# A change to a kernel

A Trainium2 kernel in raw Bass. Each change is traced through the code before it is run; then its result is given, and at the end why.

## The inputs

From the reference program:

~~~python
D_MODEL = 1024
BATCH = 1
SEQ = 256
DEPTH = 1
HEAD_DIM = 64
Q_BLOCK = 128
EPS = 1e-6
NEG = -1e30
FORCE_SCORE = 1e4
SB_HEADS = 8
SB_W = SB_HEADS * HEAD_DIM
NSA_HEADS = 8
NSA_GROUPS = 2
NSA_HPG = NSA_HEADS // NSA_GROUPS
NSA_W = NSA_HEADS * HEAD_DIM
NSA_KV_W = NSA_GROUPS * HEAD_DIM
CMP_LEN = 32
CMP_STRIDE = 16
SEL_BLOCK = 64
SEL_TOPN = 4
WINDOW = 256
HGRN_HEADS = 4
HGRN_DK = 128
HGRN_DV = 128
HGRN_K_W = HGRN_HEADS * HGRN_DK
HGRN_V_W = HGRN_HEADS * HGRN_DV
HGRN_CHUNK = 64
N_BRANCH = 3
IN_SPLITS = (SB_W, SB_W, SB_W, NSA_W, 6 * NSA_KV_W, 3 * NSA_HEADS, HGRN_K_W, HGRN_K_W, HGRN_V_W, HGRN_V_W, N_BRANCH * D_MODEL)
IN_WIDTH = sum(IN_SPLITS)
PEER_HEADS = 8
PEER_NKEYS = 128
PEER_EXPERTS = PEER_NKEYS * PEER_NKEYS
PEER_TOPK = 16
PEER_QDIM = 128
PEER_TOK_CHUNK = 128
DEPTH_2 = 2
N_A_LAYERS = DEPTH_2 // 2
N_B_LAYERS = DEPTH_2 - N_A_LAYERS
D_FF = 256 * ((8 * D_MODEL // 3 + 255) // 256)
CONV_WIDTH = 3
N_HEADS = D_MODEL // (2 * HEAD_DIM)
def setup_inputs(seed=0):
    out = dict(first_inputs(seed))
    for name, value in second_inputs(seed + 1).items():
        if name != "x":
            out[name + "_2"] = value
    return out
def setup_inputs(seed=0):
    import zlib
    import numpy as np
    out = dict(_drawn_inputs(seed))
    spreads = {}
    factors = {'norm_mix': 3.025,
     'norm_ffn': 15.169,
     'hgrn_norm': 6.316,
     'g_kv_2': 3.285,
     'g_subln_2': 50.901,
     'nsa_cmp_pe': 5.588}
    for name, (base, spread) in spreads.items():
        noise = np.random.default_rng([zlib.crc32(name.encode()), seed]).standard_normal(out[name].shape)
        drawn = base * np.exp(spread * noise) if base else spread * noise
        out[name] = jnp.asarray(drawn.astype(out[name].dtype))
    for name, factor in factors.items():
        out[name] = (out[name] * factor).astype(out[name].dtype)
    return out
~~~

## The kernel

This version passes the check below. Parts that the changes do not touch are left out, as marked.

~~~python
from contextlib import ExitStack
import concourse.bass as bass
import concourse.mybir as mybir
import numpy as np
F32, F32R = mybir.dt.float32, mybir.dt.float32r
U32 = mybir.dt.uint32
ALU = mybir.AluOpType
ACT = mybir.ActivationFunctionType
AX = mybir.AxisListType
P = 128
T, D = 256, 1024
TT = T // P
KD = D // P
HD = 64
# ... lines 15 to 18 left out
PAIRS = SB_W // P
# ... lines 20 to 25 left out
HG_HEADS = 4
# ... lines 27 to 30 left out
PANEL = 2048
PC = 256
SLOTS = 3
PE_HEADS, PE_K, PE_KEYS = 8, 16, 128
GROUP = 4
GROUPS = PE_K // GROUP
ROW = 2 * D
DIAGS = 8
LAMBDA_INIT = 0.8 - 0.6 * float(np.exp(-0.3))
DIFF_HEADS = 8
# ... lines 41 to 43 left out
def plan_panels():
    plan = []
    def add(name, count, pieces=1, words=PANEL, banks=(0, 1), spare=0):
        for j in range(count):
            b = banks[j % len(banks)] if banks else None
            plan.append((name, pieces, words, b, (b is not None) + spare))
    add("sb", 6)
    add("nsa_q", 2, pieces=4)
    add("nsa_kv", 3)
    add("nsa_gate", 1, words=KD * N_GATES, banks=(1,))
    add("hg", 8, banks=(1,))
# ... lines 55 to 62 stand in the diff
            add(name, 2)
            add(name, 1, banks=())
        add(name, 1, banks=())
    ffn("ffn0")
# ... lines 67 to 79 left out
PLAN = plan_panels()
NP = len(PLAN)
FIRST = {}
for _p, _e in enumerate(PLAN):
    FIRST.setdefault(_e[0], _p)
BANK = [e[3] for e in PLAN]
WORDS = [e[2] for e in PLAN]
# ... lines 87 to 98 stand in the diff
GAIN = {n: KD * j for n, j in (("f0", 0), ("conv", 2), ("f1", 4), ("f2", 6), ("attn", 8), ("f3", 10))}
CMP_AT = KD * 12
GAIN.update(mix=P, peer=P + KD, kv=P + 2 * KD)
TAPS = P + 3 * KD
GAIN["diff"] = TAPS + CONV_W * KD
KEYS_AT = GAIN["diff"] + 1
assert CMP_AT + CMP_LEN == P
NORMS = [("mix", 2, 1 / D, 1.0), ("hg", 8, 1 / 128, 1.0), ("peer", 2, 1 / D, 1.0), ("final", 2, 1 / D, 1.0),
# ... lines 107 to 109 left out
         ("pa", 2, 1 / D, 1.0), ("f3", 2, 1 / D, 1.0), ("p3", 2, 1 / D, 0.5)]
NIDX = {n: k for k, (n, *_) in enumerate(NORMS)}
HEAD_NORMS = ("hg", "diff")
POSTS = [("p0", "conv"), ("pc", "f1"), ("p1", "kv"), ("p2", "attn"), ("pa", "f3"), ("p3", None)]
# ... lines 114 to 120 stand in the diff
SPREAD = ["hg", "peer", "final", "p0", "pc", "p1", "p2", "pa", "p3"]
X_AT = {n: TT * (2 + HALVES * k) for n, k in POST_AT.items()}
GAINS_AT = {n: TT * (1 + HALVES * k) for n, k in POST_AT.items()}
SUM_STEPS = [1 if n in ("pc", "pa") else 3 for n, _ in POSTS]
# ... lines 125 to 130 left out
def build(nc, io):
    ctx = ExitStack()
    with ctx:
        place = {}
        def sb(name, shape, dt=F32):
            place[name] = -(-nc.sbuf_base // 32) * 32
            return ctx.enter_context(nc.sbuf_tensor(name, shape, dt))
        def over(name, shape, at, skip=0, dt=F32):
            return nc.alloc_sbuf_tensor_at(name, shape, dt, offset=place[at] + skip)
        def sem(name):
            return ctx.enter_context(nc.semaphore(name))
        raw = [sb(f"raw{s}", [P, PANEL]) for s in range(SLOTS)]
        hi = [sb(f"hi{s}", [P, PANEL], F32R) for s in range(SLOTS)]
        lo = [sb(f"lo{s}", [P, PANEL], F32R) for s in range(SLOTS)]
        x = sb("x", [P, TT, D])
        xn = sb("xn", [P, TT, D])
        xh = sb("xh", [P, KD, T], F32R)
        xl = sb("xl", [P, KD, T], F32R)
        oh = sb("oh", [P, 3, PAIRS, T], F32R)
        ol = sb("ol", [P, 3, PAIRS, T], F32R)
        ah = sb("ah", [P, 2, T], F32R)
        al = sb("al", [P, 2, T], F32R)
        ident = sb("ident", [P, P])
        cols = sb("cols", [P, KEYS_AT + PE_KEYS])
        rowbuf = sb("rowbuf", [P, 3, P])
        gb = sb("gb", [P, D])
        minus_half = sb("minus_half", [P, 16])
        slopes = sb("slopes", [P, 8])
        ss = sb("ss", [P, len(NORMS), 16])
        rstd = sb("rstd", [P, len(NORMS), 16])
# ... lines 161 to 218 left out
        a_m = [xn[:, t, :].rearrange("p (l t) -> p l t", l=LEVELS) for t in range(TT)]
        m_t = carve(KD, T, at=mixer_base - CMP_LEN * HD)
        m_tmp = [carve(4, T, at=nsa_base + 4 * T * half) for half in range(2)]
        top[0] = 0
# ... lines 223 to 233 stand in the diff
        pe_s = carve(2, PE_KEYS)
        pe_cand = carve(PE_K, PE_K)
# ... lines 236 to 245 left out
        pe_q = arena[:, 0:PE_HEADS * T].rearrange("p (h t) -> p h t", h=PE_HEADS)
# ... lines 247 to 274 left out
        PS = ctx.enter_context(nc.psum_tensor("ps", [P, 4, 512], F32))
        ACC = ctx.enter_context(nc.psum_tensor("acc", [P, 4, 512], F32))
        def bank(b):
            return PS[:, b, :] if b < 4 else ACC[:, b - 4, :]
# ... lines 279 to 287 left out
        raw_ready = [sem(f"raw_ready{s}") for s in range(SLOTS)]
        spread_loaded = sem("spread_loaded")
        hi_done, lo_done = sem("hi_done"), sem("lo_done")
        panel_used = sem("panel_used")
        evacuated = sem("evacuated")
# ... lines 293 to 296 left out
        tile_turned, tile_hi, tile_lo = ([sem(f"tile_{w}{t}") for t in range(TT)] for w in ("turned", "hi", "lo"))
# ... lines 298 to 300 left out
        sumsq = [sem(f"sumsq{t}") for t in range(TT)]
        rstd_ready = [sem(f"rstd_ready{t}") for t in range(TT)]
        rows_ready = [sem(f"rows_ready{t}") for t in range(TT)]
        hg_sq, df_sq = sem("hg_sq"), sem("df_sq")
        rstd_step = sem("rstd_step")
        turned, turned_hi, turned_lo = sem("turned"), sem("turned_hi"), sem("turned_lo")
        x_updated = sem("x_updated")
        dve_step = sem("dve_step")
        gain_used = sem("gain_used")
# ... lines 310 to 322 left out
        h_scored, h_masked, h_cross, h_out, h_o_ready = sem("h_scored"), sem("h_masked"), sem("h_cross"), sem("h_out"), sem("h_o_ready")
        h_zero = sem("h_zero")
# ... lines 325 to 330 stand in the diff
        best_ready, exp_done, gelu_done, act_ready = sem("best_ready"), sem("exp_done"), sem("gelu_done"), sem("act_ready")
        ff_hi, ff_lo = sem("ff_hi"), sem("ff_lo")
# ... lines 333 to 337 left out
        def wait(eng, s, value):
            if not isinstance(value, int) or value > 0:
                eng.wait_ge(s, value)
# ... lines 341 to 353 left out
        def rows_1024(w, c, n=PC):
            return w[:, c:c + n].rearrange("(k p) n -> p k n", p=P)
        block = ctx.enter_context(nc.Block())
        @block.sync
        def _(sp):
            sp.dma_start(x[:, :, :], io["x"][0].rearrange("(t p) d -> p t d", p=P)).then_inc(x_loaded, 16)
            def load(p, src, m=0, i=0):
                wait(sp, lo_done, p + m * i - (SLOTS - 1))
                k = src.shape[1]
                sp.dma_start(raw[p % SLOTS][:, 0:k * src.shape[2]].rearrange("p (k n) -> p k n", k=k), src)\
                    .then_inc(raw_ready[p % SLOTS], 16)
# ... lines 365 to 369 left out
            for j in range(2):
                wait(sp, lo_done, p - (SLOTS - 1))
                dst = raw[p % SLOTS][:, :].rearrange("p (k q d) -> p k q d", k=KD, q=4)
                for q in range(4):
                    h = 2 * j + q // 2 + 4 * (q % 2)
                    sp.dma_start(dst[:, :, q, :], w_in_cols(C_NQ + h * HD, HD)).then_inc(raw_ready[p % SLOTS], 16)
# ... lines 376 to 385 left out
            for b, name in enumerate(("w_branch_sb", "w_branch_nsa", "w_branch_hgrn")):
# ... lines 387 to 389 left out
                for half in range(2):
                    wait(sp, lo_done, p - (SLOTS - 1))
                    dst = raw[p % SLOTS][:, :].rearrange("p (i n) -> p i n", i=PAIRS)
                    w = io[name][0, :, half * 512:(half + 1) * 512]
                    for a in range(2):
                        src = (w.rearrange("(a i d) n -> a d i n", a=2, d=HD) if b == 1 else
# ... lines 396 to 405 stand in the diff
                else:
                    sp.wait_ge(v_used, UNITS * PE_K)
                sp.dma_start(spare_raw.rearrange("p (k n) -> p k n", k=KD), src).then_inc(spare_ready, 16)
            def load_ffn(f, s, following):
                l, k = f // 2, f % 2
                gate, up, down = (io[f"w_ffn_{n}_2"][l, k] for n in ("gate", "up", "down"))
                p0 = FIRST[f"ffn{f}"]
                def down_rows(i):
# ... lines 414 to 419 stand in the diff
                with sp.Fori(1, FF_STEPS) as i:
                    load(p0 + 1, column(gate, i), 3, i - 1)
                    load(p0 + 2, column(up, i), 3, i - 1)
                    load(p0 + 3, down_rows(i - 1), 3, i - 1)
# ... lines 424 to 459 left out
        def _(pool):
# ... lines 461 to 473 left out
            def norm_tile(name, t):
                k = NIDX[name]
                _, w, scale, factor = NORMS[k]
                c = slice(t * w // TT, (t + 1) * w // TT)
                m, rs = ss[:, k, c], rstd[:, k, c]
                pool.wait_ge(*{"hg": (hg_sq, TT * HG_HEADS), "diff": (df_sq, TT * DIFF_HEADS)}.get(name, (sumsq[t], SUMS[name])))
                if name in HALVED:
                    g.tensor_scalar(m, m, ss[:, k, TT + t:TT + t + 1], BIAS[name], ALU.add, ALU.add).then_inc(rstd_step, 1)
                else:
                    g.tensor_scalar(m, m, scale / factor ** 2, EPS / factor ** 2, ALU.mult, ALU.add).then_inc(rstd_step, 1)
                rstd_steps[0] += 1
                pool.wait_ge(rstd_step, rstd_steps[0])
                g.tensor_tensor(rs, m, minus_half[:, c], ALU.pow).then_inc(rstd_ready[t], 1)
            def norm(name):
                for t in range(TT):
                    norm_tile(name, t)
# ... lines 490 to 520 left out
            g.dma_start(gb[:, 0:HG_W], io["hgrn_norm"].partition_broadcast(P).rearrange("p a n -> p (a n)")).then_inc(spread_loaded, 16)
# ... lines 522 to 533 left out
            for name, _ in POSTS[1:]:
                gain_free[name] = (gain_used, GAINS_AT[name])
            def load_gain(name):
                pool.wait_ge(*gain_free[name])
# ... lines 538 to 549 stand in the diff
                    g.tensor_copy(idx_now[:, own], pe_idx[:, bass.ds(n * PE_K + r * GROUP, GROUP)]).then_inc(idx_copied, 1)
                    pool.wait_ge(idx_copied, 2 * (GROUPS * n + r) + 1)
                    g.tensor_tensor(pool_carrier, minus_half[:, 0:1], minus_half[:, 0:1], ALU.mult).then_inc(idx_copied, 1)
# ... lines 553 to 560 left out
                norm_tile("f0", t)
# ... lines 562 to 593 left out
        def _(act):
            def split(p, m=0, i=0):
                s = p % SLOTS
                act.wait_ge(raw_ready[s], along(LANDED, p, m, i))
                wait(act, panel_used, p + m * i - (SLOTS - 1))
                nc.scalar.activation(hi[s][:, 0:WORDS[p]], raw[s][:, 0:WORDS[p]], ACT.Copy).then_inc(hi_done, 1)
            def evac(p, out, func=ACT.Copy, scale=1.0, in_=None, m=0, i=0):
                act.wait_ge(panel_used, p + m * i + 1)
                nc.scalar.activation(out, bank(BANK[p]) if in_ is None else in_, func, scale=scale).then_inc(evacuated, 1)
# ... lines 603 to 613 left out
            def norm_rows(name):
                k = NIDX[name]
                wait(act, turned, XBASE[name])
                nc.scalar.activation(xn[:, 0, :], x[:, 0, :], ACT.Square, accum_out=ss[:, k, 0:1]).then_inc(sumsq[0], 1)
                act.wait_ge(rstd_ready[1], k + 1)
                nc.scalar.activation(xn[:, 1, :], x[:, 1, :], ACT.Copy, scale=rstd[:, k, 1:2]).then_inc(rows_ready[1], 1)
            def turn(name, out, gain):
                for b in range((SEND[name] - SBASE[name]) // 2):
                    act.wait_ge(turned, XBASE[name] + b + 1)
                    src = (PS if name == "diff" else ACC)[:, b, :].rearrange("p (k t) -> p k t", k=2)
                    if gain is None:
                        nc.scalar.activation(out[:, 2 * b:2 * b + 2, :], src, ACT.Copy).then_inc(turned_hi, 2)
                        continue
                    for j in range(2):
                        c = GAIN[gain] + (2 * b + j if gain != "diff" else 0)
                        nc.scalar.activation(out[:, 2 * b + j, :], src[:, j, :], ACT.Copy, scale=cols[:, c:c + 1])\
                            .then_inc(turned_hi, 1)
# ... lines 631 to 765 left out
            def hg_head(i):
# ... lines 767 to 775 left out
                for t in range(TT):
                    wait(act, hg_sq, TT * i - 1 + t)
                    nc.scalar.activation(hg_dump[:, t, :], bank(2)[:, t * P:(t + 1) * P], ACT.Square,
                                         accum_out=ss[:, NIDX["hg"], i + t * HG_HEADS:i + t * HG_HEADS + 1]).then_inc(hg_sq, 1)
                nc.scalar.activation(hg_o[:, :, i * P:(i + 1) * P], bank(2)[:, 0:2 * P].rearrange("p (t v) -> p t v", t=TT), ACT.Copy).then_inc(h_o_ready, 1)
# ... lines 781 to 784 left out
            for p in range(m0 + 4, FIRST["w_out"]):
                split(p + 2)
                if BANK[p] is not None:
                    gate_evac(p)
                if p == m0 + 2 * MERGE_STEP - 1:
                    turn("hg", oh[:, 2, :, :], None)
# ... lines 791 to 817 stand in the diff
                    act.wait_ge(u_used, PE_K * n + GROUP * (r + 1))
                    nc.scalar.activation(pe_gelu[:, own], pe_h[:, own], ACT.Gelu).then_inc(gelu_done, 1)
                    act.wait_ge(act_ready, GROUPS * n + r + 1)
# ... lines 821 to 827 stand in the diff
                weights(n)
                best_exp(n + 2)
            weights(UNITS - 2)
            weights(UNITS - 1)
            def turn_tile(name, t, out=xh):
                for g, ks in enumerate(TILE_KS):
                    if name in TURN_AT:
                        act.wait_ge(tile_turned[t], TURN_AT[name] + g + 1)
                    else:
                        act.wait_ge(tile_lo[t], TILE_AT[name] - KD + ks[-1] + 1)
                    for k in ks:
                        c = GAIN[name] + k
                        nc.scalar.activation(out[:, k, t * P:(t + 1) * P], turned_tile(t, k), ACT.Copy, scale=cols[:, c:c + 1]).then_inc(tile_hi[t], 1)
            def split_spare(s):
                act.wait_ge(spare_ready, 16 * (s + 1))
                wait(act, spare_used, s)
                nc.scalar.activation(spare_hi, spare_raw, ACT.Copy).then_inc(spare_hi_done, 1)
# ... lines 845 to 919 left out
                turn_tile("f0", t)
# ... lines 921 to 923 left out
            turn_tile("conv", 1)
# ... lines 925 to 950 left out
            turn_tile("f1", 1)
            ffn(1, SPARE["kv"])
            post("p1", down_sums("p1", 1), out=kvh)
            turn_tile("kv", 1, kvh)
# ... lines 955 to 981 left out
            turn_tile("attn", 1)
# ... lines 983 to 1026 left out
            turn_tile("f3", 1)
# ... lines 1028 to 1030 left out
        def _(dve):
# ... lines 1032 to 1037 left out
            def split(p, m=0, i=0):
                s = p % SLOTS
                dve.wait_ge(hi_done, p + m * i + 1)
                v.tensor_tensor(lo[s][:, 0:WORDS[p]], raw[s][:, 0:WORDS[p]], hi[s][:, 0:WORDS[p]].bitcast(F32), ALU.subtract).then_inc(lo_done, 1)
            def square(rows, dump, out):
                return v.scalar_tensor_tensor(out=dump, in0=rows, scalar=1.0, in1=rows, op0=ALU.mult, op1=ALU.mult, accum_out=out)
            def norm_rows(name):
                k = NIDX[name]
                wait(dve, turned, XBASE[name])
                square(x[:, 1, :], xn[:, 1, :], ss[:, k, 1:2]).then_inc(sumsq[1], 1)
                dve.wait_ge(rstd_ready[0], k + 1)
                v.tensor_scalar(xn[:, 0, :], x[:, 0, :], rstd[:, k, 0:1], None, ALU.mult).then_inc(rows_ready[0], 1)
            def turn(name, out_hi, out_lo, gain):
                for b in range((SEND[name] - SBASE[name]) // 2):
                    dve.wait_ge(turned_hi, SBASE[name] + 2 * b + 2)
                    src = (PS if name == "diff" else ACC)[:, b, :].rearrange("p (k t) -> p k t", k=2)
                    for j in range(2):
                        c = GAIN[gain] + (2 * b + j if gain != "diff" else 0) if gain else 0
                        s = cols[:, c:c + 1] if gain else 1.0
                        v.scalar_tensor_tensor(out=out_lo[:, 2 * b + j, :], in0=src[:, j, :], scalar=s,
                                               in1=out_hi[:, 2 * b + j, :].bitcast(F32), op0=ALU.mult, op1=ALU.subtract).then_inc(turned_lo, 1)
# ... lines 1059 to 1107 left out
            def then(ins):
                NSA_LINKS[0] += 1
                ins.then_inc(n_chain, 1)
                dve.wait_ge(n_chain, NSA_LINKS[0])
# ... lines 1112 to 1191 left out
                def then(ins, n=1):
                    ins.then_inc(h_chain, 1)
                    done[0] += 1
# ... lines 1195 to 1235 left out
            heads = lambda w: w.rearrange("p t (h d) -> p (t h) d", d=P)
# ... lines 1237 to 1241 left out
            for t in range(TT):
                own = slice(t * HG_HEADS, (t + 1) * HG_HEADS)
# ... lines 1244 to 1249 left out
            def merged(u):
# ... lines 1251 to 1264 left out
                own = m_t[:, 4 * half:4 * half + 4, :]
# ... lines 1266 to 1269 left out
                if b:
                    dve.wait_ge(m_mul, u + 1)
                    v.tensor_tensor(own, own, m_tmp[half], ALU.add).then_inc(m_added, 1)
                else:
                    dve.wait_ge(m_mul, u + 1)
            for p in range(m0 + 4, FIRST["w_out"]):
                if p > m0 + 4:
                    split(p + 2)
                b, j = divmod(p - m0, MERGE_STEP)
                if j >= 4:
                    merged(2 * b + j - 4)
                if p == m0 + 2 * MERGE_STEP + 4:
# ... lines 1282 to 1304 stand in the diff
                done = [0]
                def then(ins):
                    done[0] += 1
                    ins.then_inc(pe_chain, 1)
                def sync():
                    dve.wait_ge(pe_chain, before + done[0])
# ... lines 1311 to 1326 left out
                    then(v.max_index(idx[a][:, 8:16], vals[a][:, 8:16], src[a]))
                sync()
# ... lines 1329 to 1335 stand in the diff
            def best_pairs(n):
                then, sync, done = best_links(n, 1)
                wait(dve, exp_done, n)
                then(v.tensor_copy(pe_tif, pe_ti))
                then(v.tensor_tensor(pe_cand, pe_tv[:, 0, :].unsqueeze(2).to_broadcast([P, PE_K, PE_K]),
                                     pe_tv[:, 1, :].unsqueeze(1).to_broadcast([P, PE_K, PE_K]), ALU.add))
                sync()
                top16(then, sync, [pe_cand.rearrange("p i j -> p (i j)")], [pe_best], [pe_pos])
                v.tensor_scalar(pe_nb, pe_best[:, 0:1], -1.0, None, ALU.mult).then_inc(best_ready, 1)
                assert done[0] == BEST_LINKS[1], done
            def best_index(n):
# ... lines 1347 to 1365 left out
            def best(n, t, h):
                best_keys(n, t, h)
                best_pairs(n)
                best_index(n)
# ... lines 1370 to 1374 left out
            def dots(n, t, r):
                for k in range(r * GROUP, (r + 1) * GROUP):
                    dve.wait_ge(row_landed[k], 16 * (n + 1))
                    v.scalar_tensor_tensor(out=rows[k][:, 0:D], in0=rows[k][:, 0:D], scalar=1.0, in1=xn[:, t, :], op0=ALU.mult, op1=ALU.mult,
                                           accum_out=pe_h[:, k:k + 1]).then_inc(u_used, 1)
            def weigh(n, r):
                own = slice(r * GROUP, (r + 1) * GROUP)
# ... lines 1382 to 1384 left out
                v.tensor_tensor(pe_act[:, own], pe_gate[:, own], pe_gelu[:, own], ALU.mult).then_inc(act_ready, 1)
            def unit(n, t, ahead=None):
# ... lines 1387 to 1396 left out
                if ahead:
                    best_index(n + 2)
# ... lines 1399 to 1414 stand in the diff
                unit(n, 1, (1, n + 2 - PE_HEADS))
            with dve.Fori(UNITS - 2, UNITS) as n:
                unit(n, 1)
            def turn_tile(name, t, out_hi=xh, out_lo=xl, groups=range(len(TILE_KS))):
                own = slice(t * P, (t + 1) * P)
                for g in groups:
                    ks = TILE_KS[g]
                    dve.wait_ge(tile_hi[t], TILE_AT[name] + ks[-1] + 1)
                    for k in ks:
                        c = GAIN[name] + k
                        v.scalar_tensor_tensor(out=out_lo[:, k, own], in0=turned_tile(t, k), scalar=cols[:, c:c + 1],
                                               in1=out_hi[:, k, own].bitcast(F32), op0=ALU.mult, op1=ALU.subtract).then_inc(tile_lo[t], 1)
            def split_spare(s):
                dve.wait_ge(spare_hi_done, s + 1)
                v.tensor_tensor(spare_lo, spare_raw, spare_hi.bitcast(F32), ALU.subtract).then_inc(spare_lo_done, 1)
            dve.wait_ge(spread_loaded, 16 * 3)
            for t in range(TT):
                dve.wait_ge(v_used, PE_K * PE_HEADS * (t + 1))
                v.tensor_tensor(x[:, t, :], x[:, t, :], ACC[:, 2 * t:2 * t + 2, :].rearrange("p b n -> p (b n)"), ALU.add).then_inc(x_updated, 1)
# ... lines 1434 to 1437 left out
                    turn_tile("f0", 0, groups=(0,))
# ... lines 1439 to 1445 left out
                    turn_tile("f0", 0, groups=(1,))
                dve.wait_ge(rstd_ready[t], k + 1)
                v.tensor_scalar(xn[:, t, :], x[:, t, :], rstd[:, k, t:t + 1], None, ALU.mult).then_inc(rows_ready[t], 1)
            turn_tile("f0", 0, groups=(2,))
            turn_tile("f0", 1)
# ... lines 1451 to 1491 left out
                    dve.wait_ge(*((turned, XEND["diff"]) if name == "pa" else (tile_turned[t], len(TILE_KS) * (POST_AT[name] + (name != "p3")))))
# ... lines 1493 to 1534 left out
                def then(ins, n=1):
                    done[0] += n
                    ins.then_inc(cv_chain, n)
                    dve.wait_ge(cv_chain, c + done[0])
# ... lines 1539 to 1590 left out
                def then(ins):
                    done[0] = done[0] + 1
                    ins.then_inc(df_chain, 1)
                    dve.wait_ge(df_chain, done[0])
# ... lines 1595 to 1629 left out
            heads = lambda w: w.rearrange("p t (h e) -> p (t h) e", e=P)
            dve.wait_ge(df_o_ready, DIFF_HEADS)
            for t in range(TT):
                own = slice(t * DIFF_HEADS, (t + 1) * DIFF_HEADS)
                o = heads(df_o)[:, own]
                dve.wait_ge(rstd_ready[t], k + 1)
                v.tensor_tensor(o, o, rstd[:, k, own].unsqueeze(2).to_broadcast([P, DIFF_HEADS, P]), ALU.mult).then_inc(rows_ready[t], 1)
# ... lines 1637 to 1643 left out
        def _(pe):
            def mm(out, l, r, first, last):
                return nc.tensor.matmul(out, l, r, start=first, stop=last)
            def begin(p, m=0, i=0):
                pe.wait_ge(lo_done, p + m * i + 1)
                if BANK[p] is not None:
                    wait(pe, evacuated, along(EVAC, p, m, i) - 1)
            def exact3(out, lh, ll, rh, rl, first, last):
                mm(out, lh, rh, first, False)
                mm(out, lh, rl, False, False)
                return mm(out, ll, rh, False, last)
# ... lines 1655 to 1660 stand in the diff
                wh, wl = views(p, kt)
                c = slice(f * P, (f + 1) * P)
                for k in range(kt):
                    if stream in SBASE:
                        pe.wait_ge(turned_lo, SBASE[stream] + k + 1)
                    elif stream:
                        for t in range(TT):
                            pe.wait_ge(tile_lo[t], TILE_AT[stream] + k + 1)
                    last = exact3(out, wh[:, k, c], wl[:, k, c], rh[:, k, :], rl[:, k, :], k == 0, k == kt - 1)
                return last
            def token_tile(p, t, out, c=slice(0, PC), lh=xh, ll=xl, ks=range(KD), stream=None):
                wh, wl = views(p, KD)
                r = slice(t * P, (t + 1) * P)
                for k in ks:
                    if stream in SBASE:
                        pe.wait_ge(turned_lo, SBASE[stream] + k + 1)
                    elif stream:
                        pe.wait_ge(tile_lo[t], TILE_AT[stream] + k + 1)
                    last = exact3(out, lh[:, k, r], ll[:, k, r], wh[:, k, c], wl[:, k, c], k == 0, k == KD - 1)
                return last
            def panel_a(p, m=0, i=0, stream=None, rh=xh, rl=xl):
                begin(p, m, i)
                for f in range(2):
                    last = feature_tile(p, f, bank(BANK[p])[:, f * T:(f + 1) * T], rh=rh, rl=rl, stream=None if f else stream)
                last.then_inc(panel_used, 1)
            def panel_b(p, m=0, i=0, n=PC, lh=xh, ll=xl):
                begin(p, m, i)
                for t in range(TT):
                    last = token_tile(p, t, bank(BANK[p])[:, t * n:(t + 1) * n], slice(0, n), lh=lh, ll=ll)
                last.then_inc(panel_used, 1)
            def turn(name, rows):
                if SBASE[name]:
                    pe.wait_ge(turned_lo, SBASE[name])
                for t in range(TT):
                    pe.wait_ge(rows_ready[t], ROWS_AT[name] + 1)
                    for b in range(XEND[name] - XBASE[name]):
                        for j in range(2):
                            c = (2 * b + j) * P
                            last = nc.tensor.transpose((PS if name == "diff" else ACC)[:, b, j * T + t * P:j * T + (t + 1) * P], rows[:, t, c:c + P], ident[:, :])
                        if t == TT - 1:
                            last.then_inc(turned, 1)
# ... lines 1702 to 1843 left out
            def hg_head(i):
# ... lines 1845 to 1862 left out
                mm(out, a_x, hg_i[:, 0, i * P:(i + 1) * P], False, True).then_inc(h_out, 1)
            for i in range(HG_HEADS):
                hg_head(i)
            def branch(p):
# ... lines 1867 to 1871 left out
                last.then_inc(panel_used, 1)
            for p in range(m0 + 4, FIRST["w_out"]):
                if BANK[p] is not None:
                    fill(p)
                else:
                    if p == m0 + 2 * MERGE_STEP + 4:
                        pe.wait_ge(turned_lo, SEND["hg"])
                    branch(p)
# ... lines 1880 to 1913 stand in the diff
                        pe.wait_ge(diag_ready, PE_K * n + k + 1)
                        pe.wait_ge(row_landed[k], 16 * (n + 1))
                        for half in range(2):
                            last = mm(ACC[:, 2 * t + half, :], diag[:, k % DIAGS, :], rows[k][:, D + half * 512:D + (half + 1) * 512],
# ... lines 1918 to 1924 left out
            def turn_tile(name, t):
                pe.wait_ge(rows_ready[t], ROWS_AT[name] + 1)
                if name in HALF_AT:
                    pe.wait_ge(gain_used, GAINS_AT[POSTS[HALF_AT[name]][0]] + HALVES * (t + 1))
# ... lines 1929 to 2059 left out
            turn_tile("attn", 0)
# ... lines 2061 to 2064 left out
            turn_tile("attn", 1)
# ... lines 2066 to 2107 left out
    arrays, io = {}, {}
# ... lines 2109 to 2112 left out
        io[name] = nc.dram_tensor(f"in_{name}", a.shape, mybir.dt.from_np(a.dtype), kind="ExternalInput").ap()
# ... lines 2114 to 2117 left out
~~~

## The check

Each version is built for the chip and then run in the instruction-level simulator with its race detector on. The run must end, and the outputs must be finite and agree with the reference within bounds. A version can fail by a data race, a semaphore race, a deadlock, NaN or inf, wrong values, a read of memory that it has not written, or a refusal by the build. The simulator fills memory that was never written with NaN and refuses most reads of bytes that still belong to an earlier tile.

## Change 1, to the kernel above

~~~diff
--- before.py
+++ after.py
@@ -55,8 +55,9 @@
     for _ in range(3):
         add("merge", 4, banks=(1, 0))
         add("branch", 2, pieces=2, banks=())
-    add("w_out", 4)
-    add("peer_q", 4)
+    add("w_out", 4, banks=())
+    add("peer_q", 3, banks=())
+    add("peer_q", 1, pieces=0, banks=())
     def ffn(name):
         add(name, 1, spare=1)
         for _ in range(1, FF_STEPS):
@@ -87,12 +88,12 @@
 LANDED = [16 * sum(PLAN[q][1] for q in range(p % SLOTS, p + 1, SLOTS)) for p in range(NP)]
 EVAC = [sum(e[4] for e in PLAN[:p]) for p in range(NP + 1)]
 SPARE = {n: k for k, n in enumerate(["ffn0", "conv_in", "ffn1", "kv", "ffn2", "q", "ffn3"])}
-XPOSE = [("mix", 4), ("hg", 2), ("peer", 4), ("diff", 4)]
+XPOSE = [("mix", 4), ("hg", 2), ("diff", 4)]
 XBASE = {n: sum(b for _, b in XPOSE[:k]) for k, (n, _) in enumerate(XPOSE)}
 XEND = {n: XBASE[n] + b for n, b in XPOSE}
 SBASE = {n: 2 * b for n, b in XBASE.items()}
 SEND = {n: 2 * b for n, b in XEND.items()}
-ROWS_AT = {n: k for k, n in enumerate(["mix", "hg", "peer", "f0", "conv", "f1", "kv", "attn", "diff", "f3"])}
+ROWS_AT = {n: k for k, n in enumerate(["mix", "hg", "f0", "conv", "f1", "kv", "attn", "diff", "f3"])}
 TILE_KS = ((0, 1), (2, 3, 4), (5, 6, 7))
 TURN_AT = {n: len(TILE_KS) * k for k, n in enumerate(["f0", "conv", "f1", "kv", "attn", "f3"])}
 TILE_AT = {n: KD * k for k, n in enumerate(["f0", "conv", "f1", "kv", "f2", "attn", "f3"])}
@@ -114,7 +115,7 @@
 POST_AT = {n: k for k, (n, _) in enumerate(POSTS)}
 HALF_AT = {after: k for k, (_, after) in enumerate(POSTS) if after}
 HALVES = 2
-HALVED = [n for pair in POSTS for n in pair if n]
+HALVED = ["peer"] + [n for pair in POSTS for n in pair if n]
 SUMS = {n: sum(0 if m in HEAD_NORMS else HALVES if m in HALVED else 1 for m, *_ in NORMS[:k + 1]) for k, (n, *_) in enumerate(NORMS)}
 SCALE = {n: scale / factor ** 2 for n, _, scale, factor in NORMS}
 BIAS = {n: EPS / factor ** 2 for n, _, _, factor in NORMS}
@@ -223,11 +224,14 @@
         late = [(FIRST["ffn0"] + j) % SLOTS for j in (1, 2)]
         home = [carve(ROW) for _ in range(6)]
         rows = [over(f"rows{j}", [P, ROW], "oh", 4 * ROW * j)[:, :] for j in range(3)]
-        rows += home[1:] + home[:1]
-        rows += [raw[s][:, :] for s in late]
+        rows += home[1:4]
         rows += [over(f"rows_{w}{s}", [P, ROW], f"{w}{s}")[:, :] for w in ("hi", "lo") for s in late]
-        rows.append(over("rows_xh", [P, ROW], "xh")[:, :])
-        EARLY = 2
+        rows += [over(f"rows_{w}", [P, ROW], w)[:, :] for w in ("xh", "xl")]
+        rows += [home[4], home[5], raw[late[0]][:, :], home[0]]
+        EARLY = 3
+        wo_hi, wo_lo = (over(f"wo_{w}", [P, PANEL], o, 0, F32R)[:, :] for w, o in (("hi", "oh"), ("lo", "ol")))
+        q_last = home[4]
+        xt = home[5].rearrange("p (k t) -> p k t", k=KD)
         assert len(rows) == PE_K and place["ol"] == place["oh"] + 4 * 3 * PAIRS * T and place["al"] == place["ah"] + 4 * 2 * T
         diag = over("diag", [P, DIAGS, P], "ah")[:, :, :]
         pe_sc = carve(2, PE_HEADS, PE_KEYS)
@@ -325,6 +329,9 @@
         m_added, m_mul = sem("m_added"), sem("m_mul")
         m_hi, m_lo = sem("m_hi"), sem("m_lo")
         pe_scored, pe_sc_ready = sem("pe_scored"), sem("pe_sc_ready")
+        out_summed, x_added = sem("out_summed"), sem("x_added")
+        q_rows, q_turned, xt_ready = sem("q_rows"), sem("q_turned"), sem("xt_ready")
+        q_last_ready, q_done, q_copied = sem("q_last_ready"), sem("q_done"), sem("q_copied")
         pe_chain, idx_ready, idx_copied = sem("pe_chain"), sem("idx_ready"), sem("idx_copied")
         row_landed = [sem(f"row_landed{k}") for k in range(PE_K)]
         u_used, v_used, diag_ready = sem("u_used"), sem("v_used"), sem("diag_ready")
@@ -396,10 +403,14 @@
                                w.rearrange("(i a d) n -> a d i n", a=2, d=HD))[a]
                         sp.dma_start(dst[a * HD:(a + 1) * HD], src).then_inc(raw_ready[p % SLOTS], 16)
                     p += 1
-            for name in ("w_out", "peer_w_q"):
-                for j in range(4):
-                    load(p, rows_1024(io[name][0], j * PC))
-                    p += 1
+            for j in range(4):
+                load(p, rows_1024(io["w_out"][0], j * PC))
+                p += 1
+            for j in range(3):
+                load(p, rows_1024(io["peer_w_q"][0], j * PC))
+                p += 1
+            sp.wait_ge(m_lo, 3)
+            sp.dma_start(q_last.rearrange("p (k n) -> p k n", k=KD), rows_1024(io["peer_w_q"][0], 3 * PC)).then_inc(q_last_ready, 16)
             def load_spare(s, src):
                 if s:
                     sp.wait_ge(spare_lo_done, s)
@@ -414,6 +425,8 @@
                     return down[bass.ds(i * PC, PC), :].rearrange("(f p) n -> p f n", p=P)
                 def column(w, i):
                     return w[:, bass.ds(i * PC, PC)].rearrange("(k p) n -> p k n", p=P)
+                if f == 0:
+                    sp.wait_ge(panel_used, p0 - (SLOTS - 1))
                 load(p0, column(gate, 0))
                 if f == 0:
                     load_spare(s, column(up, 0))
@@ -538,12 +551,15 @@
                 src = spread[name]
                 g.dma_start(gb[:, 0:src.shape[1]], src.partition_broadcast(P).rearrange("p a n -> p (a n)")).then_inc(spread_loaded, 16)
             load_gain("peer")
-            norm("peer")
+            norm_tile("peer", 0)
             def gather(n):
                 pool.wait_ge(idx_ready, n + 1)
                 for r in range(GROUPS):
+                    if isinstance(n, int) and r == 0:
+                        pool.wait_ge(panel_used, FIRST["peer_q"])
+                    if isinstance(n, int) and r == 1:
+                        norm_tile("peer", 1)
                     if isinstance(n, int) and r == EARLY:
-                        pool.wait_ge(pe_scored, PE_HEADS // 2 + 1)
                         pool.wait_ge(panel_used, FIRST["ffn0"])
                     wait(pool, v_used, PE_K * (n - 1) + GROUP * (r + 1))
                     own = slice(r * GROUP, (r + 1) * GROUP)
@@ -791,27 +807,52 @@
             for n, f in enumerate((slice(0, 4), slice(4, 6), slice(6, 8))):
                 act.wait_ge(m_added, 3 + n)
                 nc.scalar.activation(xh[:, f, :], m_t[:, f, :], ACT.Copy).then_inc(m_hi, 1)
-            for j in range(4):
-                split(FIRST["w_out"] + j + 2)
-            act.wait_ge(evacuated, EVAC[FIRST["peer_q"]])
-            norm_rows("peer")
-            turn("peer", xh, "peer")
+            split(FIRST["w_out"] + 2)
+            p = FIRST["w_out"] + 3
+            act.wait_ge(raw_ready[p % SLOTS], LANDED[p])
+            act.wait_ge(panel_used, FIRST["w_out"])
+            nc.scalar.activation(wo_hi, raw[p % SLOTS][:, :], ACT.Copy).then_inc(hi_done, 1 + 4)
+            def square_rows(t):
+                k = NIDX["peer"]
+                for b in range(HALVES):
+                    act.wait_ge(x_added, HALVES * t + b + 1)
+                    half = slice(b * 512, (b + 1) * 512)
+                    nc.scalar.activation(xn[:, t, half], x[:, t, half], ACT.Square, scale=SCALE["peer"] ** 0.5,
+                                         accum_out=ss[:, k, TT * b + t:TT * b + t + 1]).then_inc(sumsq[t], 1)
+            def rows_turned(t):
+                for g in range(2):
+                    act.wait_ge(q_turned, 2 * t + g + 1)
+                    nc.scalar.activation(xt[:, 4 * g:4 * g + 4, t * P:(t + 1) * P], bank((0 if t else 4) + g).rearrange("p (k t) -> p k t", k=4),
+                                         ACT.Copy).then_inc(xt_ready, 1)
+            def query(t, h):
+                n = PE_HEADS * t + h
+                act.wait_ge(q_done, n + 1)
+                nc.scalar.activation(pe_q[:, h, t * P:(t + 1) * P], bank(6 + n % 2)[:, 0:P], ACT.Copy).then_inc(q_copied, 1)
+            def scores(h):
+                act.wait_ge(pe_scored, h + 1)
+                nc.scalar.activation(pe_sc[:, :, h, :], ACC[:, 0:2, 0:P], ACT.Copy).then_inc(pe_sc_ready, 1)
             def best_exp(n):
                 act.wait_ge(best_ready, n + 1)
                 nc.scalar.activation(pe_exp[:, bass.ds(n * PE_K, PE_K)], pe_best, ACT.Exp, bias=pe_nb,
                                      accum_out=pe_sum[:, bass.ds(n, 1)]).then_inc(exp_done, 1)
-            p0 = FIRST["peer_q"]
-            for j in range(4):
-                if j < 3:
-                    split(p0 + j + 2)
-                evac(p0 + j, pe_q[:, 2 * j:2 * j + 2, :].rearrange("p h t -> p (h t)"))
-                if j == 2:
-                    best_exp(0)
-                act.wait_ge(pe_scored, j + 1)
-                own = slice(j % 2 * 2 * P, (j % 2 + 1) * 2 * P)
-                for a in range(2):
-                    nc.scalar.activation(pe_sc[:, a, 2 * j:2 * j + 2, :].rearrange("p h k -> p (h k)"), ACC[:, 2 * a + j // 2, own],
-                                         ACT.Copy).then_inc(pe_sc_ready, 1)
+            square_rows(0)
+            rows_turned(0)
+            query(0, 0)
+            best_exp(0)
+            query(0, 1)
+            query(0, 2)
+            scores(1)
+            square_rows(1)
+            for h in range(3, PE_HEADS):
+                query(0, h)
+                scores(h - 1)
+            rows_turned(1)
+            scores(PE_HEADS - 1)
+            for h in range(PE_HEADS):
+                query(1, h)
+                if h == 3:
+                    best_exp(1)
+            split(FIRST["ffn0"])
             def weights(n):
                 for r in range(GROUPS):
                     own = slice(r * GROUP, (r + 1) * GROUP)
@@ -821,7 +862,6 @@
                     for k in range(r * GROUP, (r + 1) * GROUP):
                         wait(act, v_used, PE_K * n + k + 1 - DIAGS)
                         nc.scalar.activation(diag[:, k % DIAGS, :], ident[:, :], ACT.Copy, scale=pe_act[:, k:k + 1]).then_inc(diag_ready, 1)
-            best_exp(1)
             weights(0)
             best_exp(2)
             with act.Fori(1, UNITS - 2) as n:
@@ -1282,23 +1322,28 @@
                     merged_low(slice(0, 4), 1)
                 if p == m0 + 2 * MERGE_STEP - 1:
                     turn("hg", oh[:, 2, :, :], ol[:, 2, :, :], None)
-            for j in range(4):
-                p = FIRST["w_out"] + j
-                split(p + 2)
-                dve.wait_ge(panel_used, p + 1)
-                xc = x[:, :, j * PC:(j + 1) * PC]
-                v.tensor_tensor(xc, xc, bank(BANK[p]).rearrange("p (t n) -> p t n", t=TT), ALU.add).then_inc(evacuated, 1)
-            dve.wait_ge(evacuated, EVAC[FIRST["peer_q"]])
-            norm_rows("peer")
-            turn("peer", xh, xl, "peer")
-            dve.wait_ge(turned, XEND["peer"])
+            split(FIRST["w_out"] + 2)
+            p = FIRST["w_out"] + 3
+            dve.wait_ge(hi_done, p + 1)
+            v.tensor_tensor(wo_lo, raw[p % SLOTS][:, :], wo_hi.bitcast(F32), ALU.subtract).then_inc(lo_done, 1 + 4)
+            def add_output(t):
+                for b in range(HALVES):
+                    if t:
+                        dve.wait_ge(panel_used, FIRST["w_out"] + 2 * (b + 1))
+                    else:
+                        dve.wait_ge(out_summed, b + 1)
+                    xc = x[:, t, b * 512:(b + 1) * 512]
+                    v.tensor_tensor(xc, xc, bank(2 * t + b), ALU.add).then_inc(x_added, 1)
+            def scale_rows(t):
+                dve.wait_ge(x_added, HALVES * (t + 1))
+                dve.wait_ge(rstd_ready[t], NIDX["peer"] + 1)
+                for b in range(HALVES):
+                    half = slice(b * 512, (b + 1) * 512)
+                    v.scalar_tensor_tensor(out=xn[:, t, half], in0=x[:, t, half], scalar=rstd[:, NIDX["peer"], t:t + 1], in1=gb[:, half],
+                                           op0=ALU.mult, op1=ALU.mult).then_inc(gain_used if b else q_rows, 1)
+            add_output(0)
             dve.wait_ge(spread_loaded, 16 * 2)
-            for t in range(TT):
-                dve.wait_ge(rows_ready[t], ROWS_AT["peer"] + 1)
-                v.tensor_tensor(xn[:, t, :], xn[:, t, :], gb[:, :], ALU.mult).then_inc(gain_used, 1)
-            dve.wait_ge(gain_used, TT)
-            p0 = FIRST["peer_q"]
-            split(p0 + 2)
+            scale_rows(0)
             BEST_LINKS = (17, 13, 14)
             def best_links(n, part):
                 before = sum(BEST_LINKS) * n + sum(BEST_LINKS[:part])
@@ -1329,7 +1374,10 @@
             def best_keys(n, t, h):
                 then, sync, done = best_links(n, 0)
                 scores = PS[:, :, :].rearrange("p (a g) (h k) -> p a (g h) k", a=2, h=PE_HEADS // 2) if t else pe_sc
-                then(v.tensor_copy(pe_s, scores[:, :, bass.ds(h, 1), :].rearrange("p a h k -> p a (h k)")))
+                own = scores[:, :, bass.ds(h, 1), :].rearrange("p a h k -> p a (h k)")
+                if isinstance(n, int) and n == 0:
+                    own = PS[:, 0:2, 0:PE_KEYS]
+                then(v.tensor_copy(pe_s, own))
                 sync()
                 top16(then, sync, [pe_s[:, a, :] for a in range(2)], [pe_tv[:, a, :] for a in range(2)], [pe_ti[:, a, :] for a in range(2)])
                 assert done[0] == BEST_LINKS[0], done
@@ -1399,16 +1447,23 @@
                 weigh(n, 2)
                 dots(n, t, 3)
                 weigh(n, 3)
+            dve.wait_ge(pe_scored, 1)
+            best(0, 0, 0)
+            add_output(1)
+            dve.wait_ge(pe_sc_ready, 1)
+            best_keys(1, 0, 1)
+            scale_rows(1)
+            best_pairs(1)
+            best_index(1)
             dve.wait_ge(pe_sc_ready, 2)
-            best(0, 0, 0)
-            split(p0 + 3)
-            best(1, 0, 1)
-            dve.wait_ge(pe_sc_ready, PE_HEADS)
+            dve.wait_ge(gain_used, TT)
+            dve.wait_ge(q_rows, TT)
             unit(0, 0, (0, 2))
-            split(p0 + 4)
+            split(FIRST["ffn0"])
+            dve.wait_ge(pe_sc_ready, PE_HEADS - 1)
             with dve.Fori(1, PE_HEADS - 2) as n:
                 unit(n, 0, (0, n + 2))
-            dve.wait_ge(pe_scored, PE_HEADS // 2 + 1)
+            dve.wait_ge(panel_used, FIRST["ffn0"])
             with dve.Fori(PE_HEADS - 2, PE_HEADS) as n:
                 unit(n, 0, (1, n + 2 - PE_HEADS))
             with dve.Fori(PE_HEADS, UNITS - 2) as n:
@@ -1655,6 +1710,8 @@
             def views(p, kt):
                 if p is None:
                     return [w.rearrange("p (k n) -> p k n", k=kt) for w in (spare_hi, spare_lo)]
+                if p == FIRST["w_out"] + 3:
+                    return [w.rearrange("p (k n) -> p k n", k=kt) for w in (wo_hi, wo_lo)]
                 s = p % SLOTS
                 return [w[s][:, :WORDS[p]].rearrange("p (k n) -> p k n", k=kt) for w in (hi, lo)]
             def feature_tile(p, f, out, kt=KD, rh=xh, rl=xl, stream=None):
@@ -1880,34 +1937,82 @@
                 if p == m0 + 2 * MERGE_STEP - 1:
                     pe.wait_ge(m_mul, 3)
                     turn("hg", hg_o)
-            p = FIRST["w_out"]
-            begin(p)
-            for n, ks in enumerate((range(0, 4), range(4, 6), range(6, 8))):
-                pe.wait_ge(m_lo, n + 1)
-                token_tile(p, 0, bank(BANK[p])[:, 0:PC], ks=ks)
-            token_tile(p, 1, bank(BANK[p])[:, PC:2 * PC]).then_inc(panel_used, 1)
-            for j in range(1, 4):
-                panel_b(p + j)
-            turn("peer", xn)
-            def peer_scores(out, t, heads):
-                for h in heads:
-                    for a in range(2):
-                        r = slice(a * HD, (a + 1) * HD)
-                        last = mm(out[:, 2 * a + h // 4, (h % 4) * P:(h % 4 + 1) * P], pe_q[r, h, t * P:(t + 1) * P], cols[r, KEYS_AT:KEYS_AT + PE_KEYS], True, True)
-                last.then_inc(pe_scored, 1)
-            def first_scores(j):
-                pe.wait_ge(evacuated, EVAC[FIRST["peer_q"]] + j + 1)
-                wait(pe, pe_sc_ready, 2 * j)
-                peer_scores(ACC, 0, (2 * j, 2 * j + 1))
+            w0, q0 = FIRST["w_out"], FIRST["peer_q"]
+            def out_tile(j, t, ks=range(KD)):
+                return token_tile(w0 + j, t, bank(2 * t + j // 2)[:, j % 2 * PC:(j % 2 + 1) * PC], ks=ks)
+            def turn_rows(t, g):
+                if g:
+                    pe.wait_ge(gain_used, t + 1)
+                else:
+                    pe.wait_ge(q_rows, t + 1)
+                for k in range(4):
+                    c = slice((4 * g + k) * P, (4 * g + k + 1) * P)
+                    last = nc.tensor.transpose(bank((0 if t else 4) + g)[:, k * P:(k + 1) * P], xn[:, t, c], ident[:, :])
+                last.then_inc(q_turned, 1)
+            def query(t, h):
+                n = PE_HEADS * t + h
+                j, f = divmod(h, 2)
+                if j < 3:
+                    pe.wait_ge(raw_ready[(q0 + j) % SLOTS], LANDED[q0 + j])
+                else:
+                    pe.wait_ge(q_last_ready, 16)
+                w = (raw[(q0 + j) % SLOTS][:, :] if j < 3 else q_last).rearrange("p (k n) -> p k n", k=KD)
+                wait(pe, q_copied, n - 1)
+                for k in range(KD):
+                    if k % 4 == 0:
+                        pe.wait_ge(xt_ready, 2 * t + k // 4 + 1)
+                    last = mm(bank(6 + n % 2)[:, 0:P], w[:, k, f * P:(f + 1) * P], xt[:, k, t * P:(t + 1) * P], k == 0, k == KD - 1)
+                last.then_inc(q_done, 1)
+            def scores(t, h, out):
+                pe.wait_ge(q_copied, PE_HEADS * t + h + 1)
+                for a in range(2):
+                    r = slice(a * HD, (a + 1) * HD)
+                    last = mm(out[a], pe_q[r, h, t * P:(t + 1) * P], cols[r, KEYS_AT:KEYS_AT + PE_KEYS], True, True)
+                return last
+            def first_scores(h):
+                wait(pe, pe_sc_ready, h - 1)
+                scores(0, h, [bank((4 if h else 0) + a)[:, 0:P] for a in range(2)]).then_inc(pe_scored, 1)
+            def later_scores(h):
+                last = scores(1, h, [PS[:, 2 * a + h // 4, h % 4 * P:(h % 4 + 1) * P] for a in range(2)])
+                if h % 2:
+                    last.then_inc(panel_used, 1)
+            pe.wait_ge(evacuated, EVAC[w0])
             for j in range(4):
-                panel_a(FIRST["peer_q"] + j, stream=None if j else "peer")
+                begin(w0 + j)
                 if j == 0:
-                    first_scores(0)
-                if j > 1:
-                    first_scores(j - 1)
-            first_scores(3)
-            peer_scores(PS, 1, range(PE_HEADS))
-            pe.wait_ge(pe_sc_ready, PE_HEADS)
+                    for n, ks in enumerate((range(0, 4), range(4, 6), range(6, 8))):
+                        pe.wait_ge(m_lo, n + 1)
+                        out_tile(j, 0, ks)
+                else:
+                    last = out_tile(j, 0)
+                    if j % 2:
+                        last.then_inc(out_summed, 1)
+            out_tile(0, 1).then_inc(panel_used, 1)
+            turn_rows(0, 0)
+            out_tile(1, 1, range(0, 2))
+            turn_rows(0, 1)
+            out_tile(1, 1, range(2, 4))
+            pe.wait_ge(x_added, HALVES)
+            query(0, 0)
+            out_tile(1, 1, range(4, 6))
+            first_scores(0)
+            out_tile(1, 1, range(6, 8)).then_inc(panel_used, 1)
+            out_tile(2, 1).then_inc(panel_used, 1)
+            out_tile(3, 1).then_inc(panel_used, 1)
+            query(0, 1)
+            for h in range(2, PE_HEADS):
+                query(0, h)
+                first_scores(h - 1)
+            pe.wait_ge(pe_chain, 1)
+            for g in range(2):
+                turn_rows(1, g)
+            first_scores(PE_HEADS - 1)
+            query(1, 0)
+            for h in range(1, PE_HEADS):
+                query(1, h)
+                later_scores(h - 1)
+            later_scores(PE_HEADS - 1)
+            pe.wait_ge(pe_sc_ready, PE_HEADS - 1)
             for t in range(TT):
                 def expert_sums(n, first=False, final=False):
                     for k in range(PE_K):
~~~

### Trace

1. Hunks in order.
   - Plan: `w_out` and `peer_q` lose their banks; the last `peer_q` panel has 0 pieces.
   - `XPOSE` and `ROWS_AT` drop "peer"; `HALVED` gains it.
   - The 16 gather rows are reordered, with xl in place of raw[late[1]], and `EARLY` becomes 3. `wo_hi`/`wo_lo` lie over oh/ol, `q_last` over home[4], `xt` over home[5].
   - Eight semaphores are added.
   - SP: three `peer_w_q` loads, a separate `q_last` DMA, and a new wait before ffn0's first load.
   - Pool: norm of tile 1 moves into `gather`.
   - ACT, DVE, PE: output sums go to banks 0-3, turned rows to banks 4, 5 (t=0) and 0, 1 (t=1), queries to 6/7, scores to 0/1, then 4/5, then PS.

2. Panel counters. Let w0 be the first `w_out` panel, q0 = w0+4, p0 = q0+4. After `split(w0+2)`, hi_done and lo_done read w0+3. The wo split adds `1 + 4`, giving w0+8 = p0, so `split(FIRST["ffn0"])` gives p0+1, the value its DVE half awaits. panel_used gains 4 from `out_tile(j, 1)` and 4 from odd `later_scores`, reaching p0. EVAC adds nothing for these eight panels and no `evacuated` increment remains there. Counts agree.

3. Raw slots. `load(q0+2)` waits lo_done >= w0+4, met only after `wo_lo` has read w0+3's raw. Queries read raw directly: could `load(p0)`, slot (q0+1)%3, overwrite panel q0+1 too soon? lo_done already reads p0, so only the added `sp.wait_ge(panel_used, p0 - (SLOTS - 1))` guards it. That value, q0+2, comes from `later_scores(3)`, issued after `query(1,3)`, the last reader; the Trainium skill says matmuls complete in program order. p0+1 and p0+2 follow `load_spare`, which waits for all of v_used.

4. wo buffers. ACT waits panel_used >= w0 before writing over oh, so the branch matmuls are finished; DVE writes ol after hi_done. Each takes 8192 bytes of a 12288-byte buffer. `views` returns them for w0+3. Rows 0-2 overwrite them only after Pool's `panel_used, FIRST["peer_q"]`.

5. Gather rows: 3+3+4+2+4 = 16. Rounds 0-2 use oh/ol, home[1..3], hi/lo of the late slots, xh, xl. Their last reader is `out_tile(3,1)`, covered by panel_used >= q0. Round 3 uses home[4] (q_last), home[5] (xt), raw[late[0]] (panel q0+2) and home[0] (pe_q). These are read until `later_scores(7)`, which brings panel_used to p0, the round's wait. Is xl safe at the other end? f0's tile turning on PE follows the expert sums; ACT writes xh after `tile_turned`, and DVE writes xl after `tile_hi`. Ordered.

6. `q_last` is loaded into the arena after `m_lo` 3. The merge's low part is then done, and its reads of m_t with it; the hi copies precede the low ones. The exact arena offsets are left out, but earlier mixer data feeds those merges.

7. Output sums. t=0 fills banks 0, 1; `out_summed` comes after j=1 and j=3, so `add_output(0)` reads finished banks. t=1 fills banks 2, 3 and waits panel_used w0+2 and w0+4. Starting j=1 in bank 0 clears flags across that bank, but j=0's group is complete and its data stays. The split `out_tile(1,1,...)` group in bank 2 is interleaved only with writes to banks 4, 5, 6, 0, 1, so its flags survive.

8. Norm. `square_rows` places halves at ss columns t and 2+t; `norm_tile` adds m and `TT + t` with BIAS, and Square carries `SCALE ** 0.5`. SUMS["peer"] is 1+0+2 = 3 and matches one mix plus two halves. `scale_rows` overwrites the ACT dump in xn only after rstd_ready 3. gain_used reaches 2, equal to GAINS_AT["p0"].

9. PSUM reuse. `first_scores(0)` writes banks 0/1 after `x_added` 2. DVE's copy of them is pe_chain 1, awaited by PE before `turn_rows(1, g)`. Banks 4/5: `query(0,0)` waits xt_ready 2 before `first_scores(1)`, and each later h waits pe_sc_ready h-1: h=7 waits 6, which `scores(1..6)` supply. Bank 6+n%2 waits q_copied n-1, so n=2 needs 1 and n=15 needs 14. `later_scores(0)` writes banks 0 and 2 after `query(1,0)` saw xt_ready 4; bank 2 was read before q_rows 2. Expert sums into 4-7 follow pe_sc_ready 7 and q_copied 16. No pair collides.

10. Is there a cycle? `gather(0)` round 1 blocks Pool on sumsq[1], from ACT `square_rows(1)`, needing x_added 3 and 4 from DVE after `best(0)`. best(0) needs pe_scored 1, from PE after q_copied 1, and ACT does `query(0,0)` before `best_exp(0)`. DVE `scale_rows(1)` needs Pool's tile 1, and Pool got idx_ready 1 already. PE's t=1 turn needs those. ACT's `best_exp(1)` needs `best_pairs(1)`, which follows scale_rows(1) and exp_done 1. Then `unit(0)` needs round-3 rows, needing panel_used p0, reached by PE and ACT without any unit. ACT's split(p0) needs SP's load at q0+2. Every chain ends.

11. Would `norm_tile("peer", 1)` be emitted twice? That needs a second integer `gather` call; the calling lines are left out, so nothing is concluded.

12. pe_sc head 0 is never written. Only n=0 would read it, and it reads `PS[:, 0:2, 0:PE_KEYS]`. n=1 waits pe_sc_ready 1 (head 1), unit(0) looks ahead to head 2 after pe_sc_ready 2, and the Fori waits 7. Closed.

13. Values. Queries now use xn·gain turned by PE, multiplied in plain F32 from raw and xt: w[:, k, f*P..] gives head 2j+f, the same mapping as before. `raw`, `q_last`, `xt` and `ident` are all F32, and matmuls write PSUM fp32. Operands are legal. No precision loss is evident.

14. Removed waits: `turned, XEND["peer"]` protected the in-place gain multiply, which is gone. `pe_scored` 5 is replaced by panel_used p0. The riskiest access is round 3's rows over live q_last, xt and pe_q, closed by `pool.wait_ge(panel_used, FIRST["ffn0"])`; next is load(p0), closed by its new wait. Unseen uses of the removed names remain the main doubt. The forecast is a pass.

Verdict before the run: it passes the check (chance of passing: 82 in 100).

### Result

The version passed the check. It also gave the right result on a Trainium2 chip.

## Why change 1 passed

A near version failed with a data race:

~~~text
PsumBankConflict: PSUM bank conflict (core 0): PE WRITE(ps) and the earlier PE WRITE(ps) both use PSUM bank 0, partitions 0-31, and nothing orders them: the earlier instruction is PE instruction #2497 and engine PE is only synchronized with PE instructions through #2490. PSUM collision: two Tensor Engine matmuls from different row tiles (stationary operands at SBUF partitions 0 and 64, tiling mode 64x128) write the same PSUM bank quadrant (partitions 0-127 and 0-127) without ordering. The PE array runs different row tiles of one tiling mode concurrently; on trn2 this is NRT error 1004 (PSUM_COLLISION) at 4 or more fp32 columns per matmul and silently wrong sums at 1-2 columns.
[cut]
~~~

From that version to this one:

~~~diff
--- before.py
+++ after.py
@@ -831,6 +831,5 @@
             def scores(h):
                 act.wait_ge(pe_scored, h + 1)
-                nc.scalar.activation(pe_sc[:, :, h, :], bank(4 + h % 2)[:, 0:2 * P].rearrange("p (a k) -> p a k", a=2),
-                                     ACT.Copy).then_inc(pe_sc_ready, 1)
+                nc.scalar.activation(pe_sc[:, :, h, :], ACC[:, 0:2, 0:P], ACT.Copy).then_inc(pe_sc_ready, 1)
             def best_exp(n):
                 act.wait_ge(best_ready, n + 1)
@@ -1378,5 +1377,5 @@
                 own = scores[:, :, bass.ds(h, 1), :].rearrange("p a h k -> p a (h k)")
                 if isinstance(n, int) and n == 0:
-                    own = bank(0)[:, 0:2 * PE_KEYS].rearrange("p (a k) -> p a k", a=2)
+                    own = PS[:, 0:2, 0:PE_KEYS]
                 then(v.tensor_copy(pe_s, own))
                 sync()
@@ -1972,7 +1971,6 @@
                 return last
             def first_scores(h):
-                b = bank(4 + h % 2 if h else 0)
-                wait(pe, pe_sc_ready, h - 2)
-                scores(0, h, [b[:, a * P:(a + 1) * P] for a in range(2)]).then_inc(pe_scored, 1)
+                wait(pe, pe_sc_ready, h - 1)
+                scores(0, h, [bank((4 if h else 0) + a)[:, 0:P] for a in range(2)]).then_inc(pe_scored, 1)
             def later_scores(h):
                 last = scores(1, h, [PS[:, 2 * a + h // 4, h % 4 * P:(h % 4 + 1) * P] for a in range(2)])
~~~

The easiest place to break is the pair of score matmuls per head. In `scores`, `r = slice(a * HD, (a + 1) * HD)` starts the operands at SBUF partition 0 for `a` = 0 and 64 for `a` = 1. These are two row tiles, issued back to back with no wait between them. The Trainium skill's PSUM page states that different row tiles cannot access one PSUM bank at the same time and that software must prevent it. TensorE's in-order matmuls do not, since the row tiles run concurrently.

This version separates them by bank: `bank((4 if h else 0) + a)` gives banks 0 and 1 for head 0, and 4 and 5 for heads 1 to 7. `PS[:, 2 * a + h // 4, ...]` gives bank 0 or 1 for `a` = 0 and 2 or 3 for `a` = 1. The readers follow: `PS[:, 0:2, 0:PE_KEYS]` and `ACC[:, 0:2, 0:P]`.

The near version set `b = bank(4 + h % 2 if h else 0)` and put both halves in columns of `b`. Its message names bank 0, partitions 0 and 64 and tiling mode 64x128, so the pair is likely head 0's two matmuls. In its `first_scores`, heads 1 to 7 shared a bank the same way; the printed part of the message does not show them.

Bank 1 changes row tile between `first_scores(0)` and `later_scores(4)`, and `pe.wait_ge(pe_chain, 1)` lies between.

The trace in hindsight. The forecast was right. Step 9 decided it: its recounted waits (`pe_sc_ready` 6 at h=7, `q_copied` 14 at n=15, `pe_chain` 1 before t=1's turning) hold. Step 9's "No pair collides" is true, but it weighed only bank reuse between writers and readers. It never asked whether the two halves of one head, at partitions 0 and 64, share a bank, which is the risk the near version hit. Step 14 therefore named a different riskiest access. Step 6 leaned on left-out arena offsets and step 11 on left-out `gather` calls; the passing run settles both doubts, and that of unseen uses of removed names, for the simulator. The chip run gave the right result.

When a change moves PSUM outputs of matmuls whose operands start at different SBUF partitions (here 0 and 64), check that unsynchronized row tiles of one tiling mode do not write the same PSUM bank quadrant; disjoint columns and TensorE's program order are not enough.
